# A change to a kernel

A Trainium2 kernel in Tile for eight cores. Each change is traced through the code before it is run; then its result is given, and at the end why.

## The inputs

From the reference program:

~~~python
D_MODEL = 1024
BATCH = 1
SEQ = 256
DEPTH = 2
CHUNK = 64
WINDOW = 128
WIN_CHUNKS = WINDOW // CHUNK
BAND = (WIN_CHUNKS + 1) * CHUNK
HEAD_DIM = 64
ATTN_WIDTH = D_MODEL // 2
N_Q_HEADS = ATTN_WIDTH // HEAD_DIM
N_KV_HEADS = N_Q_HEADS // 4
KV_WIDTH = N_KV_HEADS * HEAD_DIM
LRU_WIDTH = D_MODEL
LRU_BLOCKS = 16
LRU_BLOCK = LRU_WIDTH // LRU_BLOCKS
CONV_WIDTH = 4
LRU_C = 8.0
N_MEM = 256
MEM_HEADS = 4
MEM_WIDTH = D_MODEL // 2
MEM_HEAD_DIM = MEM_WIDTH // MEM_HEADS
N_BRANCH = 3
D_FF = 11 * D_MODEL // 4
EPS = 1e-6
IN_WIDTH = ATTN_WIDTH + 2 * KV_WIDTH + 2 * LRU_WIDTH + MEM_WIDTH + N_BRANCH * D_MODEL
kernel_name = 'hybrid_swa_rglru_memory_macaron'
~~~

The reference program's inputs, by name, type and shape, before any split over the cores:

~~~text
x: bfloat16 [1, 256, 1024]
mem: bfloat16 [1, 256, 1024]
ffn1_norm: bfloat16 [2, 1024]
ffn1_w_gate: bfloat16 [2, 1024, 2816]
ffn1_w_up: bfloat16 [2, 1024, 2816]
ffn1_w_down: bfloat16 [2, 2816, 1024]
mix_norm: bfloat16 [2, 1024]
w_in: bfloat16 [2, 1024, 6400]
gate_bias: bfloat16 [2, 3072]
attn_sinks: bfloat16 [2, 8]
w_attn_out: bfloat16 [2, 512, 1024]
conv_w: bfloat16 [2, 4, 1024]
conv_b: bfloat16 [2, 1024]
lru_wa: bfloat16 [2, 16, 64, 64]
lru_ba: bfloat16 [2, 1024]
lru_wx: bfloat16 [2, 16, 64, 64]
lru_bx: bfloat16 [2, 1024]
lru_lambda: bfloat16 [2, 1024]
w_lru_out: bfloat16 [2, 1024, 1024]
mem_norm: bfloat16 [2, 1024]
w_mem_kv: bfloat16 [2, 1024, 1024]
w_mem_out: bfloat16 [2, 512, 1024]
w_out: bfloat16 [2, 1024, 1024]
ffn2_norm: bfloat16 [2, 1024]
ffn2_w_gate: bfloat16 [2, 1024, 2816]
ffn2_w_up: bfloat16 [2, 1024, 2816]
ffn2_w_down: bfloat16 [2, 2816, 1024]
final_norm: bfloat16 [1024]
~~~

## The kernel

This version passes the check below. Lines that stand in the diff are not repeated here, as marked.

~~~python
import numpy as np
import concourse.bass as bass
from concourse import mybir
BF = mybir.dt.bfloat16
F16 = mybir.dt.float16
F32 = mybir.dt.float32
I32 = mybir.dt.int32
ALU = mybir.AluOpType
ACTF = mybir.ActivationFunctionType
AX = mybir.AxisListType
CORES = ("core_a", "core_b", "hbm")
G8 = [list(range(8))]
DEPTH = 2
EPS = 1e-6
XR, YR, QK, CQ, VV, GG, WIN = 0, 128, 256, 384, 512, 576, 960
def input_shard_spec():
    return {
        "ffn1_w_gate": (None, None, CORES),
        "ffn1_w_up": (None, None, CORES),
        "ffn1_w_down": (None, CORES, None),
        "ffn2_w_gate": (None, None, CORES),
        "ffn2_w_up": (None, None, CORES),
        "ffn2_w_down": (None, CORES, None),
        "mix_norm": (None, CORES),
        "ffn2_norm": (None, CORES),
        "final_norm": (CORES,),
        "attn_sinks": (None, CORES),
        "w_attn_out": (None, None, CORES),
        "conv_w": (None, None, CORES),
        "conv_b": (None, CORES),
        "lru_wa": (None, CORES, None, None),
        "lru_ba": (None, CORES),
        "lru_wx": (None, CORES, None, None),
        "lru_bx": (None, CORES),
        "lru_lambda": (None, CORES),
        "w_lru_out": (None, None, CORES),
        "w_mem_out": (None, None, CORES),
        "w_out": (None, None, CORES),
    }
def _bias_table():
    q = np.arange(256)
    k = np.arange(256)
    dist = np.abs(q[:, None] - k[None, :]).astype(np.float32)
    dc = q[:, None] // 64 - k[None, :] // 64
# ... lines 45 to 51 stand in the diff
def kernel(tc, ins, outs):
    nc = tc.nc
    V, S, PE, GP, SY = nc.vector, nc.scalar, nc.tensor, nc.gpsimd, nc.sync
    NB = 2 * (7 * DEPTH)
    pid = nc.sync.partition_id()
    pidg = nc.gpsimd.partition_id()
    bias_tab = nc.inline_tensor(_bias_table(), name="alibi_bias")
    ident_np = nc.inline_tensor(np.eye(128, dtype=np.float32), name="ident_f32")
    from contextlib import ExitStack
    es = ExitStack()
    with es:
        const = es.enter_context(tc.sbuf_pool(name="const", bufs=1))
        wp = es.enter_context(tc.sbuf_pool(name="wp", bufs=1))
        wf = es.enter_context(tc.sbuf_pool(name="wf", bufs=2))
        evp = es.enter_context(tc.sbuf_pool(name="evp", bufs=1))
        wk = es.enter_context(tc.sbuf_pool(name="wk", bufs=2))
        pp = es.enter_context(tc.psum_pool(name="pp", bufs=8))
        def ps(shape, dt=F32):
            return pp.tile(shape, dt, name="ps", tag="ps")
        bufs = {}
        for l in range(DEPTH):
            for t in range(2):
# ... lines 74 to 81 stand in the diff
            sem = cc.sems[sem_of[key]]
            kw = {"rearrange": pattern} if alltoall else {"repeat": pattern}
            inc = cc.remote_dma_broadcast_einops(dst[:], src, remote_sem=sem, **kw)
            cc.wait_inc(sem, inc, acquire=[dst[:]])
        chain = []
        DEPTHQ = 3
        SYNC = mybir.DependencyInfo(mybir.DependencyClass.Sync, mybir.DependencyReason.DATA)
        def wload(out, in_):
            i = SY.dma_start(out=out, in_=in_)
            if len(chain) >= DEPTHQ:
                tc.add_manual_dep(i.ins, chain[-DEPTHQ].ins.name, SYNC, reason="pace weight loads")
            chain.append(i)
        def rows(ap):
            return ap.rearrange("(k p) n -> p k n", p=128)
        W = {}
        def load_ffn(n, l):
            for nm in ("gate", "up"):
                src = rows(ins[f"ffn{n}_w_{nm}"][l])
                tl = wf.tile([128, 8, 352], BF, name=f"w{nm}", tag=f"w{nm}")
                for k in (0, 4):
                    wload(tl[:, k:k + 4, :], src[:, k:k + 4, :])
                W[nm, n, l] = tl
            tl = wf.tile([128, 3, 1024], BF, name="wdown", tag="wdown")
            src = ins[f"ffn{n}_w_down"][l]
# ... lines 106 to 127 stand in the diff
            wload(tl[64:128], ins["w_mem_out"][l].rearrange("(r p) n -> p r n", p=64))
            W["am", l] = tl
            tl = wp.tile([128, 8, 128], BF, name=f"wlru{l}")
            wload(tl[:], rows(ins["w_lru_out"][l]))
            W["lru", l] = tl
            tl = wp.tile([128, 8, 128], BF, name=f"wout{l}")
            wload(tl[:], rows(ins["w_out"][l]))
            W["out", l] = tl
        x_tok = wp.tile([128, 2, 1024], BF, name="x_tok", tag="k4", bufs=3)
        xin = ins["x"][0].rearrange("(t p) n -> p t n", p=128)
        SY.dma_start(out=x_tok[:, 0, :], in_=xin[:, 0, :])
        SY.dma_start(out=x_tok[:, 1, :], in_=xin[:, 1, :])
        x_own = const.tile([128, 2, 128], BF, name="x_own")
# ... lines 141 to 149 stand in the diff
        GP.dma_start(out=prow[13:14, :], in_=ins["final_norm"][:].rearrange("(o p) -> o p", o=1))
        GP.dma_start(out=prow[14:22, :], in_=ins["conv_w"].rearrange("l j c -> (l j) c"))
        GP.dma_start(out=prow[22:24, :], in_=ins["conv_b"][:, :])
        GP.dma_start(out=prow[24:26, :], in_=ins["lru_ba"][:, :])
        GP.dma_start(out=prow[26:28, :], in_=ins["lru_bx"][:, :])
        GP.dma_start(out=prow[28:30, :], in_=ins["lru_lambda"][:, :])
        GP.dma_start(out=prow[30:36, :], in_=ins["gate_bias"].rearrange("l (b c) -> (l b) c", b=3)[:, bass.ds(pidg * 128, 128)])
        GP.dma_start(out=prow[36:52, :], in_=ins["mem_norm"].rearrange("l (k p) -> (l k) p", p=128))
        sink_row = const.tile([1, 2], BF, name="sink_row")
        GP.dma_start(out=sink_row[:], in_=ins["attn_sinks"].rearrange("l o -> o l"))
        abias = const.tile([128, 384], F32, name="abias")
        GP.dma_start(out=abias[:], in_=bias_tab[bass.ds(pidg, 1), :, :].rearrange("o p k -> (o p) k"))
        load_ffn(1, 0)
# ... lines 163 to 174 stand in the diff
        for l in range(DEPTH):
            for nm in ("wa", "wx"):
                tl = const.tile([128, 128], BF, name=f"blk_{nm}{l}")
                V.memset(tl[:], 0.0)
                for j in range(2):
                    GP.dma_start(out=tl[64 * j:64 * j + 64, 64 * j:64 * j + 64], in_=ins[f"lru_{nm}"][l, j])
                blk[nm, l] = tl
        identb = const.tile([128, 128], BF, name="identb")
        V.tensor_copy(identb[:], identf[:])
        identh = const.tile([128, 128], F16, name="identh")
        V.tensor_copy(identh[:], identf[:])
        onesf = const.tile([128, 128], F32, name="onesf")
        V.memset(onesf[:], 1.0)
        onesb = const.tile([128, 1], BF, name="onesb")
# ... lines 189 to 259 stand in the diff
                for l in range(DEPTH):
# ... lines 261 to 344 stand in the diff
                PE.matmul(p[:], identb[:], ev[:, r, :], start=(r == 0), stop=(r == 7))
            if rb is None:
                V.scalar_tensor_tensor(xres[t][:], p[:], 0.25, xres[t][:], ALU.mult, ALU.add)
            else:
# ... lines 349 to 465 stand in the diff
            V.tensor_tensor(gz[:], pG[:], rb[:].unsqueeze(1).to_broadcast([128, 3, 128]), ALU.mult)
            gt = wk.tile([128, 3, 128], F32, name="gt")
# ... lines 468 to 539 stand in the diff
~~~

## The check

Each version is built for the chip and then run in the instruction-level simulator with its race detector on. The run must end, and the outputs must be finite and agree with the reference within bounds. A version can fail by a data race, a semaphore race, a deadlock, NaN or inf, wrong values, a read of memory that it has not written, or a refusal by the build. The simulator fills memory that was never written with NaN and refuses most reads of bytes that still belong to an earlier tile. Tile gives a tile its slot at its first write; tiles of one tag take their slots in the order in which the code first writes them, while other ready work may be reordered; a deadlock over slots is found when the kernel is built.

## Change 1, to the kernel above

~~~diff
--- before.py
+++ after.py
@@ -45,7 +45,7 @@
     ok = (dc >= 0) & (dc <= 2)
     tab = np.zeros((8, 128, 384), np.float32)
     for h in range(8):
-        b = np.where(ok, -np.float32(2.0 ** (-(h + 1))) * dist, np.float32(-1e30))
+        b = np.where(ok, np.float32(2.0 ** (-(h + 1))) * dist, np.float32(1e30))
         tab[h, :, 0:128] = b[0:128, 0:128]
         tab[h, :, 128:384] = b[128:256, :]
     return tab
@@ -74,8 +74,11 @@
                 for nm, shp in (("b1", [128, 8, 128]), ("a1", [128, 8, 130]), ("c", [128, 8, 2, 128]),
                                 ("d", [128, 8, 128]), ("e", [128, 8, 130]), ("b2", [128, 8, 128]),
                                 ("a2", [128, 8, 130])):
-                    bufs[nm, l, t] = evp.tile(shp, BF, name=f"rx_{nm}_{l}_{t}")
-        cc = es.enter_context(tc.collective(replica_groups=G8, shared_outs=[b[:] for b in bufs.values()], sems=NB))
+                    if l == 0:
+                        bufs[nm, l, t] = evp.tile(shp, BF, name=f"rx_{nm}_{t}")
+                    else:
+                        bufs[nm, l, t] = bufs[nm, 0, t]
+        cc = es.enter_context(tc.collective(replica_groups=G8, shared_outs=[b[:] for k, b in bufs.items() if k[1] == 0], sems=NB))
         sem_of = {k: i for i, k in enumerate(bufs)}
         def send(key, src, pattern, alltoall=False):
             dst = bufs[key]
@@ -106,22 +109,24 @@
             wload(tl[:, 0:2, :], src[0:256, :].rearrange("(k p) n -> p k n", p=128))
             wload(tl[0:96, 2, :], src[256:352, :])
             W["down", n, l] = tl
-        def load_win(l):
-            tl = wp.tile([128, 8, WIN], BF, name=f"win{l}", tag="win")
-            src = rows(ins["w_in"][l])
-            hm = pid // 2
-            for dst, off, n in ((XR, pid * 128 + 768, 128), (YR, pid * 128 + 1792, 128), (QK, pid * 64, 64),
-                                (QK + 64, pid // 4 * 64 + 512, 64), (CQ, hm * 128 + 2816, 128),
-                                (VV, pid // 4 * 64 + 640, 64), (GG, pid * 128 + 3328, 128),
-                                (GG + 128, pid * 128 + 4352, 128), (GG + 256, pid * 128 + 5376, 128)):
-                wload(tl[:, :, dst:dst + n], src[:, :, bass.ds(off, n)])
-            W["in", l] = tl
         def load_memkv(l):
             tl = wp.tile([128, 8, 192], BF, name=f"wmkv{l}")
             src = rows(ins["w_mem_kv"][l])
             wload(tl[:, :, 0:128], src[:, :, bass.ds(pid // 2 * 128, 128)])
             wload(tl[:, :, 128:192], src[:, :, bass.ds(pid * 64 + 512, 64)])
             W["mkv", l] = tl
+        def load_win(l):
+            tl = wp.tile([128, 8, WIN], BF, name=f"win{l}")
+            src = rows(ins["w_in"][l])
+            hm = pid // 2
+            for dst, off, n in ((XR, pid * 128 + 768, 128), (QK, pid * 64, 64),
+                                (QK + 64, pid // 4 * 64 + 512, 64), (CQ, hm * 128 + 2816, 128),
+                                (YR, pid * 128 + 1792, 128), (VV, pid // 4 * 64 + 640, 64), (GG, pid * 128 + 3328, 128),
+                                (GG + 128, pid * 128 + 4352, 128), (GG + 256, pid * 128 + 5376, 128)):
+                if dst == GG:
+                    load_memkv(l)
+                wload(tl[:, :, dst:dst + n], src[:, :, bass.ds(off, n)])
+            W["in", l] = tl
         def load_br(l):
             tl = wp.tile([128, 8, 128], BF, name=f"wam{l}")
             wload(tl[0:64], ins["w_attn_out"][l].rearrange("(r p) n -> p r n", p=64))
@@ -141,9 +146,10 @@
         SY.dma_start(out=x_own[:], in_=xin[:, :, bass.ds(pid * 128, 128)])
         identf = const.tile([128, 128], F32, name="identf")
         S.dma_start(out=identf[:], in_=ident_np[:, :])
+        prow0 = const.tile([8, 128], BF, name="prow0")
+        S.dma_start(out=prow0[:], in_=ins["ffn1_norm"][0].rearrange("(k p) -> k p", p=128))
         prow = const.tile([128, 128], BF, name="prow")
         V.memset(prow[:], 0.0)
-        GP.dma_start(out=prow[0:8, :], in_=ins["ffn1_norm"][0].rearrange("(k p) -> k p", p=128))
         GP.dma_start(out=prow[8:10, :], in_=ins["mix_norm"][:, :])
         GP.dma_start(out=prow[10:12, :], in_=ins["ffn2_norm"][:, :])
         GP.dma_start(out=prow[12:13, :], in_=ins["ffn1_norm"][1:2, bass.ds(pidg * 128, 128)])
@@ -163,12 +169,10 @@
         mem_tok = wp.tile([128, 2, 1024], BF, name="mem_tok", tag="k4", bufs=3)
         wload(mem_tok[:], ins["mem"][0].rearrange("(t p) n -> p t n", p=128))
         load_win(0)
-        load_memkv(0)
         load_br(0)
         load_ffn(2, 0)
         load_ffn(1, 1)
         load_win(1)
-        load_memkv(1)
         load_br(1)
         load_ffn(2, 1)
         blk = {}
@@ -189,71 +193,103 @@
         V.memset(onesb[:], 1.0)
         onesrow = const.tile([1, 128], BF, name="onesrow")
         V.memset(onesrow[:], 1.0)
+        g_ffn1_0 = const.tile([128, 8], F32, name="g_ffn1_0")
+        pt = ps([128, 8], BF)
+        PE.transpose(pt[:, :], prow0[:], identb[0:8, 0:8])
+        V.tensor_copy(g_ffn1_0[:], pt[:])
         par = const.tile([128, 52], F32, name="par")
-        pt = ps([128, 128], BF)
-        PE.transpose(pt[:, :], prow[:], identb[:])
-        V.tensor_copy(par[:], pt[:, 0:52])
-        g_ffn1_0 = par[:, 0:8]
         def pcol(i):
             return par[:, i:i + 1]
-        sink = const.tile([128, 2], F32, name="sink")
-        pt = ps([128, 2])
-        PE.matmul(pt[:], onesrow[:], sink_row[:], start=True, stop=True)
-        V.tensor_copy(sink[:], pt[:])
-        nlam = const.tile([128, 2], F32, name="nlam")
-        V.tensor_scalar(nlam[:], par[:, 28:30], -1.0, None, ALU.mult)
-        absl = const.tile([128, 2], F32, name="absl")
-        V.tensor_tensor(absl[:], par[:, 28:30], nlam[:], ALU.max)
-        el = const.tile([128, 2], F32, name="el")
-        S.activation(el[:], absl[:], ACTF.Exp, scale=-1.0)
-        sp = const.tile([128, 2], F32, name="sp")
-        S.activation(sp[:], el[:], ACTF.Ln, bias=1.0)
-        V.scalar_tensor_tensor(sp[:], nlam[:], 0.0, sp[:], ALU.max, ALU.add)
+        nsink = const.tile([128, 2], F32, name="nsink")
         cdec = const.tile([128, 2], F32, name="cdec")
-        V.tensor_scalar(cdec[:], sp[:], -4.0, None, ALU.mult)
         hbias = const.tile([128, 12], F32, name="hbias")
-        V.tensor_scalar(hbias[:], par[:, 24:36], 0.5, None, ALU.mult)
-        def rsqrt32(ss, pool):
-            x = pool.tile([128, 1], F32, name="nr_x")
-            V.tensor_scalar(x[:], ss[:], 1024 * EPS, None, ALU.add)
-            y = pool.tile([128, 1], I32, name="nr_y0")
-            V.tensor_scalar(y[:], x[:].bitcast(I32), -0.5, float(0x5F3759DF), ALU.mult, ALU.add)
+        convd = {}
+        def load_params():
+            pt = ps([128, 128], BF)
+            PE.transpose(pt[:, :], prow[:], identb[:])
+            V.tensor_copy(par[:], pt[:, 0:52])
+            V.tensor_scalar(hbias[:], par[:, 24:36], 0.5, None, ALU.mult)
+            pt = ps([128, 2])
+            PE.matmul(pt[:], onesrow[:], sink_row[:], start=True, stop=True)
+            V.tensor_scalar(nsink[:], pt[:], -1.0, None, ALU.mult)
+            nlam = const.tile([128, 2], F32, name="nlam")
+            V.tensor_scalar(nlam[:], par[:, 28:30], -1.0, None, ALU.mult)
+            absl = const.tile([128, 2], F32, name="absl")
+            V.tensor_tensor(absl[:], par[:, 28:30], nlam[:], ALU.max)
+            el = const.tile([128, 2], F32, name="el")
+            S.activation(el[:], absl[:], ACTF.Exp, scale=-1.0)
+            sp = const.tile([128, 2], F32, name="sp")
+            S.activation(sp[:], el[:], ACTF.Ln, bias=1.0)
+            V.scalar_tensor_tensor(sp[:], nlam[:], 0.0, sp[:], ALU.max, ALU.add)
+            V.tensor_scalar(cdec[:], sp[:], -4.0, None, ALU.mult)
+            for l in range(DEPTH):
+                for j in range(4):
+                    cd = const.tile([128, 128], BF, name=f"convd{l}{j}")
+                    GP.tensor_scalar(cd[:], identf[:], pcol(14 + 4 * l + j), None, ALU.mult)
+                    convd[l, j] = cd
+        K1, K2 = 0.703952253, 2.38924456
+        RC = 0.5 * K1 ** 3 * 32.0
+        def rsqrt(x):
+            y = wk.tile([128, 1], I32, name="nr_y0")
+            V.tensor_scalar(y[:], x[:].bitcast(I32), -0.5, float(0x5F1FFFF9), ALU.mult, ALU.add)
             y = y[:].bitcast(F32)
-            t = pool.tile([128, 1], F32, name="nr_t")
+            t = wk.tile([128, 1], F32, name="nr_t")
             V.scalar_tensor_tensor(t[:], y, x[:], y, ALU.mult, ALU.mult)
-            V.scalar_tensor_tensor(t[:], t[:], -10.0 / 3.0, t[:], ALU.add, ALU.mult)
-            z = pool.tile([128, 1], F32, name="nr_z")
-            V.scalar_tensor_tensor(z[:], t[:], 5.0, y, ALU.add, ALU.mult)
+            z = wk.tile([128, 1], F32, name="nr_z")
+            V.scalar_tensor_tensor(z[:], t[:], -K2, y, ALU.add, ALU.mult)
             V.scalar_tensor_tensor(t[:], z[:], x[:], z[:], ALU.mult, ALU.mult)
-            V.tensor_scalar(t[:], t[:], -0.5 * (3.0 / 8.0) ** 3, 1.5 * 3.0 / 8.0, ALU.mult, ALU.add)
-            r = pool.tile([128, 1], F32, name="nr_r")
-            V.tensor_tensor(r[:], t[:], z[:], ALU.mult)
+            r = wk.tile([128, 1], F32, name="nr_r", bufs=4)
+            V.scalar_tensor_tensor(r[:], t[:], -3.0 / K1 ** 2, z[:], ALU.add, ALU.mult)
             return r
-        def tok_norm(src, width, nm):
+        def tok_sumsq(src):
             junk = wk.tile([128, 1024], BF, name="tn_junk", tag="k2", bufs=4)
             ss = wk.tile([128, 1], F32, name="tn_ss")
             S.activation(junk[:], src, ACTF.Square, accum_out=ss[:])
-            ss = rsqrt32(ss, wk)
+            return ss
+        def tok_norm(src, ss):
+            V.tensor_scalar(ss[:], ss[:], 1024 * EPS, None, ALU.add)
+            r = rsqrt(ss)
             xn = wk.tile([128, 1024], F16, name="tn_xn", tag="k2", bufs=4)
-            V.tensor_scalar(xn[:], src, ss[:], 32.0, ALU.mult, ALU.mult)
+            V.tensor_scalar(xn[:], src, r[:], RC, ALU.mult, ALU.mult)
             return xn
         xres = [const.tile([128, 128], F32, name=f"xres{t}") for t in range(2)]
-        h0 = []
-        for t in range(2):
-            xn = tok_norm(x_tok[:, t, :], 1024, "x")
+        h0 = [wk.tile([128, 8, 128], F16, name=f"h0_{t}", bufs=1) for t in range(2)]
+        def prep_x(t, ss):
+            xn = tok_norm(x_tok[:, t, :], ss)
             p = ps([128, 8, 128], F16)
             for k in range(8):
                 PE.transpose(p[:, k, :], xn[:, 128 * k:128 * k + 128], identh[:])
-            h = const.tile([128, 8, 128], BF, name=f"h0_{t}")
-            V.tensor_tensor(h[:], p[:], g_ffn1_0.unsqueeze(2).to_broadcast([128, 8, 128]), ALU.mult)
-            h0.append(h)
+            V.tensor_tensor(h0[t][:], p[:], g_ffn1_0[:].unsqueeze(2).to_broadcast([128, 8, 128]), ALU.mult)
             p = ps([128, 128], BF)
             PE.transpose(p[:], x_own[:, t, :], identb[:])
             S.copy(xres[t][:], p[:])
-        memT = [wp.tile([128, 8, 256], F16, name=f"memT{l}", tag="k4", bufs=3) for l in range(DEPTH)]
-        def prep_mem():
+        memT = [None, None]
+        kmem, vmem = {}, {}
+        class Thread:
+            pe = 0.0
+            def __init__(self, t0):
+                self.now = t0
+            def mm(self, dt):
+                Thread.pe = max(Thread.pe, self.now) + dt
+                self.now = Thread.pe
+            def lat(self, dt):
+                self.now += dt
+            def at(self, t):
+                self.now = max(self.now, t)
+        def run(threads):
+            live = [(th, g) for th, g in threads]
+            while live:
+                th, g = min(live, key=lambda a: a[0].now)
+                try:
+                    next(g)
+                except StopIteration:
+                    live = [x for x in live if x[1] is not g]
+        U = 0.066
+        def mem_thread(th):
+            for l in range(DEPTH):
+                memT[l] = wp.tile([128, 8, 256], F16, name=f"memT{l}", tag="k4", bufs=3)
             for t in range(2):
-                xn = tok_norm(mem_tok[:, t, :], 1024, "m")
+                xn = tok_norm(mem_tok[:, t, :], tok_sumsq(mem_tok[:, t, :]))
                 p = ps([128, 8, 128], F16)
                 for k in range(8):
                     PE.transpose(p[:, k, :], xn[:, 128 * k:128 * k + 128], identh[:])
@@ -261,84 +297,120 @@
                     gm = par[:, 36 + 8 * l:44 + 8 * l]
                     V.tensor_tensor(memT[l][:, :, 128 * t:128 * t + 128], p[:],
                                     gm.unsqueeze(2).to_broadcast([128, 8, 128]), ALU.mult)
-        kmem, vmem = {}, {}
-        def mem_kv(l):
-            w = W["mkv", l]
-            p = ps([128, 256])
-            for k in range(8):
-                PE.matmul(p[:], w[:, k, 0:128], memT[l][:, k, :], start=(k == 0), stop=(k == 7))
-            kt = const.tile([128, 256], F16, name=f"kmem{l}")
-            S.copy(kt[:], p[:])
-            p = ps([128, 2, 64])
-            for m in range(2):
+                th.mm(0.6)
+                yield
+            for l in range(DEPTH):
+                th.now = max(th.now, 16.0)
+                yield
+                w = W["mkv", l]
+                p = ps([128, 256])
                 for k in range(8):
-                    PE.matmul(p[:, m, :], memT[l][:, k, 128 * m:128 * m + 128], w[:, k, 128:192],
-                              start=(k == 0), stop=(k == 7))
-            vt = const.tile([128, 2, 64], F16, name=f"vmem{l}")
-            S.copy(vt[:], p[:])
-            kmem[l], vmem[l] = kt, vt
-        def norm_in(key):
+                    PE.matmul(p[:], w[:, k, 0:128], memT[l][:, k, :], start=(k == 0), stop=(k == 7))
+                kt = const.tile([128, 256], F16, name=f"kmem{l}")
+                S.copy(kt[:], p[:])
+                p = ps([128, 2, 64])
+                for m in range(2):
+                    for k in range(8):
+                        PE.matmul(p[:, m, :], memT[l][:, k, 128 * m:128 * m + 128], w[:, k, 128:192],
+                                  start=(k == 0), stop=(k == 7))
+                vt = const.tile([128, 2, 64], F16, name=f"vmem{l}")
+                S.copy(vt[:], p[:])
+                kmem[l], vmem[l] = kt, vt
+                th.mm(1.6)
+                th.lat(35.0)
+                yield
+        def norm_dve(key):
             ev = bufs[key]
             ss = wk.tile([128, 1], F32, name="ss")
             V.tensor_reduce(ss[:], ev[:, :, 128:130], AX.XY, ALU.add)
-            r = rsqrt32(ss, wk)
+            r = rsqrt(ss)
             dg = wk.tile([128, 128], F32, name="dg")
-            V.tensor_scalar(dg[:], identf[:], r[:], 32.0, ALU.mult, ALU.mult)
+            V.tensor_scalar(dg[:], identf[:], r[:], RC, ALU.mult, ALU.mult)
+            return r, dg
+        def norm_bc(dg):
             p = ps([128, 128])
             PE.matmul(p[:], onesf[:], dg[:], start=True, stop=True)
-            rb = wk.tile([128, 128], F32, name="rb", bufs=3)
+            rb = wk.tile([128, 128], F32, name="rb", bufs=4)
             S.copy(rb[:], p[:])
-            return r, rb
-        def x_out(t, key, gcol):
+            return rb
+        def x_out(th, t, key, gcol):
             msg = wk.tile([128, 130], BF, name="msgx")
-            V.tensor_scalar(msg[:, 0:128], xres[t][:], pcol(gcol), None, ALU.mult)
             sq = wk.tile([128, 128], BF, name="sq")
             S.activation(sq[:], xres[t][:], ACTF.Square)
+            V.tensor_scalar(msg[:, 0:128], xres[t][:], pcol(gcol), None, ALU.mult)
             p = ps([128, 1])
             PE.matmul(p[:], sq[:], onesb[:], start=True, stop=True)
-            V.tensor_copy(msg[:, 128:129], p[:])
-            V.tensor_tensor(msg[:, 129:130], p[:], msg[:, 128:129], ALU.subtract)
+            V.tensor_scalar(msg[:, 128:129], p[:], 128 * EPS, None, ALU.add)
+            V.scalar_tensor_tensor(msg[:, 129:130], p[:], 128 * EPS, msg[:, 128:129], ALU.add, ALU.subtract)
             send(key, msg[:], "R p f -> S p R f")
-        def ffn_up(n, l, t, rhs, rb):
+            th.lat(2.9)
+        def ffn(th, n, l, t, key):
             wg, wu = W["gate", n, l], W["up", n, l]
-            pg = ps([128, 3, 128])
-            pu = ps([128, 3, 128])
-            for w, p in ((wg, pg), (wu, pu)):
-                for m in range(3):
-                    mw = 128 if m < 2 else 96
+            if key is None:
+                rhs = lambda k: h0[t][:, k, :]
+                rb = None
+            else:
+                ev = bufs[key]
+                rhs = lambda k: ev[:, k, 0:128]
+                _, dg = norm_dve(key)
+            hid = wk.tile([128, 3, 128], BF, name="hid")
+            pgu = []
+            for m in range(3):
+                mw = 128 if m < 2 else 96
+                p = ps([128, 2, 128])
+                for j, w in enumerate((wg, wu)):
                     for k in range(8):
-                        PE.matmul(p[0:mw, m, :], w[:, k, 128 * m:128 * m + mw], rhs(k), start=(k == 0), stop=(k == 7))
-            hid = wk.tile([128, 3, 128], BF, name="hid")
-            for sl, mw in ((slice(0, 2), 128), (slice(2, 3), 96)):
-                nm = sl.stop - sl.start
-                if rb is not None:
-                    z = wk.tile([128, nm, 128], F32, name=f"z{nm}")
-                    V.tensor_tensor(z[0:mw], pg[0:mw, sl, :], rb[0:mw].unsqueeze(1).to_broadcast([mw, nm, 128]), ALU.mult)
-                    zin = z[0:mw]
-                else:
-                    zin = pg[0:mw, sl, :]
-                th = wk.tile([128, nm, 128], F32, name=f"th{nm}")
-                S.activation(th[0:mw], zin, ACTF.Tanh, scale=0.5)
-                V.scalar_tensor_tensor(th[0:mw], th[0:mw], 1.0, zin, ALU.add, ALU.mult)
-                V.tensor_tensor(hid[0:mw, sl, :], th[0:mw], pu[0:mw, sl, :], ALU.mult)
-            return hid
-        def ffn_down(n, l, t, hid):
+                        PE.matmul(p[0:mw, j, :], w[:, k, 128 * m:128 * m + mw], rhs(k), start=(k == 0), stop=(k == 7))
+                    if m == 1 and j == 0 and key is not None:
+                        rb = norm_bc(dg)
+                    if not (m == 2 and j == 1):
+                        th.mm(8 * U)
+                        yield
+                pgu.append(p)
+                if m >= 1:
+                    ms = (0, 1) if m == 1 else (2,)
+                    zs, ths = [], []
+                    for mm in ms:
+                        mw = 128 if mm < 2 else 96
+                        pg = pgu[mm]
+                        if rb is not None:
+                            z = wk.tile([128, 128], F32, name="z", bufs=4)
+                            V.tensor_tensor(z[0:mw], pg[0:mw, 0, :], rb[0:mw], ALU.mult)
+                            zs.append(z[0:mw])
+                        else:
+                            zs.append(pg[0:mw, 0, :])
+                    for i, mm in enumerate(ms):
+                        mw = 128 if mm < 2 else 96
+                        tt = wk.tile([128, 128], F32, name="th", bufs=4)
+                        S.activation(tt[0:mw], zs[i], ACTF.Tanh, scale=0.5)
+                        ths.append(tt)
+                    for i, mm in enumerate(ms):
+                        mw = 128 if mm < 2 else 96
+                        V.scalar_tensor_tensor(ths[i][0:mw], ths[i][0:mw], 1.0, zs[i], ALU.add, ALU.mult)
+                    for i, mm in enumerate(ms):
+                        mw = 128 if mm < 2 else 96
+                        V.tensor_tensor(hid[0:mw, mm, :], ths[i][0:mw], pgu[mm][0:mw, 1, :], ALU.mult)
+            th.mm(8 * U)
+            th.lat(1.2)
+            yield
             wd = W["down", n, l]
             part = wk.tile([128, 8, 128], BF, name="part", tag="k2", bufs=4)
-            for h in range(2):
-                p = ps([128, 4, 128])
-                for j in range(4):
-                    m = 4 * h + j
+            for ci, (a, b) in enumerate(((0, 3), (3, 6), (6, 8))):
+                p = ps([128, b - a, 128])
+                for m in range(a, b):
                     for k in range(3):
                         kw = 128 if k < 2 else 96
-                        PE.matmul(p[:, j, :], wd[0:kw, k, 128 * m:128 * m + 128], hid[0:kw, k, :],
+                        PE.matmul(p[:, m - a, :], wd[0:kw, k, 128 * m:128 * m + 128], hid[0:kw, k, :],
                                   start=(k == 0), stop=(k == 2))
-                if h == 0:
-                    V.tensor_copy(part[:, 0:4, :], p[:])
+                if ci == 1:
+                    V.tensor_copy(part[:, a:b, :], p[:])
                 else:
-                    S.copy(part[:, 4:8, :], p[:])
+                    S.copy(part[:, a:b, :], p[:])
+                th.mm(3 * (b - a) * U)
+                yield
             send((f"b{n}", l, t), part[:], "R p S f -> S p R f", alltoall=True)
-        def ffn_sum(n, l, t, rb):
+            th.lat(0.4 + 1.7)
+            yield
             ev = bufs[f"b{n}", l, t]
             p = ps([128, 128])
             for r in range(8):
@@ -349,117 +421,160 @@
                 d = wk.tile([128, 128], F32, name="dx")
                 V.scalar_tensor_tensor(d[:], p[:], 0.25, rb[:], ALU.mult, ALU.mult)
                 V.tensor_tensor(xres[t][:], xres[t][:], d[:], ALU.add)
-        xr_all = [const.tile([128, 259], F32, name=f"xr{l}") for l in range(DEPTH)]
+            th.mm(8 * U)
+            th.lat(0.5)
+            yield
+        xr_all = [const.tile([128, 260], F16, name=f"xr{l}") for l in range(DEPTH)]
         k_all = [const.tile([64, 256], F16, name=f"kk{l}") for l in range(DEPTH)]
         v_all = [const.tile([128, 2, 64], F16, name=f"vv{l}") for l in range(DEPTH)]
         h_all = [const.tile([128, 256], F32, name=f"hh{l}") for l in range(DEPTH)]
         for l in range(DEPTH):
             V.memset(xr_all[l][:, 0:3], 0.0)
-        def softmax_T(src, nk, mx_extra, scale, nm):
+        def exp_rows(src, nk, extra, nm):
             m = wk.tile([128, 1], F32, name=f"m_{nm}")
-            V.tensor_reduce(m[:], src, AX.X, ALU.max)
-            if mx_extra is not None:
-                V.tensor_tensor(m[:], m[:], mx_extra, ALU.max)
-            nm_ = wk.tile([128, 1], F32, name=f"nm_{nm}")
-            V.tensor_scalar(nm_[:], m[:], -scale, None, ALU.mult)
+            V.tensor_reduce(m[:], src, AX.X, ALU.min)
+            if extra is not None:
+                V.tensor_tensor(m[:], m[:], extra, ALU.min)
             p = wk.tile([128, 256], F16, name=f"p_{nm}")
             den = wk.tile([128, 1], F32, name=f"den_{nm}")
-            S.activation(p[:, 0:nk], src, ACTF.Exp, bias=nm_[:], scale=scale, accum_out=den[:])
-            if mx_extra is not None:
+            S.activation(p[:, 0:nk], src, ACTF.Exp, bias=m[:], scale=-1.0, accum_out=den[:])
+            if extra is not None:
                 es_ = wk.tile([128, 1], F32, name=f"es_{nm}")
-                S.activation(es_[:], mx_extra, ACTF.Exp, bias=nm_[:])
+                S.activation(es_[:], extra, ACTF.Exp, bias=m[:], scale=-1.0)
                 V.tensor_tensor(den[:], den[:], es_[:], ALU.add)
             V.reciprocal(den[:], den[:])
-            V.tensor_scalar(p[:, 0:nk], p[:, 0:nk], den[:], None, ALU.mult)
-            pT = ps([128, 2, 128], F16)
+            dgp = wk.tile([128, 128], F16, name=f"dg_{nm}")
+            V.tensor_scalar(dgp[:], identf[:], den[:], None, ALU.mult)
+            return p, dgp
+        def flip(p, dgp, nk, nm, eng):
+            pT = ps([128, 2, 128])
             for j in range(nk // 128):
-                PE.transpose(pT[:, j, :], p[:, 128 * j:128 * j + 128], identh[:])
+                PE.matmul(pT[:, j, :], p[:, 128 * j:128 * j + 128], dgp[:], start=True, stop=True)
             pS = wk.tile([128, 2, 128], F16, name=f"pS_{nm}")
-            V.tensor_copy(pS[:, 0:nk // 128, :], pT[:, 0:nk // 128, :])
+            if eng == "v":
+                V.tensor_copy(pS[:, 0:nk // 128, :], pT[:, 0:nk // 128, :])
+            else:
+                S.copy(pS[:, 0:nk // 128, :], pT[:, 0:nk // 128, :])
             return pS
-        def mixer(l, t):
+        def mixer(th, l, t):
             ev = bufs["a1", l, t]
             w = W["in", l]
             ts = slice(128 * t, 128 * t + 128)
-            r, rb = norm_in(("a1", l, t))
+            r, dg = norm_dve(("a1", l, t))
+            def proj(out, c):
+                for k in range(8):
+                    PE.matmul(out, w[:, k, c:c + 128], ev[:, k, 0:128], start=(k == 0), stop=(k == 7))
+            if l == 0:
+                th.at(13.0)
+                yield
             pA = ps([128, 2, 128])
-            for j, c in enumerate((XR, YR)):
-                for k in range(8):
-                    PE.matmul(pA[:, j, :], w[:, k, c:c + 128], ev[:, k, 0:128], start=(k == 0), stop=(k == 7))
+            proj(pA[:, 0, :], XR)
+            th.mm(8 * U)
+            yield
             pB = ps([128, 320])
-            for j, c in enumerate((QK, CQ)):
-                for k in range(8):
-                    PE.matmul(pB[:, 128 * j:128 * j + 128], w[:, k, c:c + 128], ev[:, k, 0:128], start=(k == 0), stop=(k == 7))
-            for k in range(8):
-                PE.matmul(pB[:, 256:320], ev[:, k, 0:128], w[:, k, VV:VV + 64], start=(k == 0), stop=(k == 7))
-            xr, yr = xr_all[l], wk.tile([128, 128], F32, name="yr")
+            proj(pB[:, 0:128], QK)
+            th.mm(8 * U)
+            yield
+            proj(pB[:, 128:256], CQ)
+            rb = norm_bc(dg)
+            th.mm(12 * U)
+            yield
+            xr = xr_all[l]
             V.tensor_tensor(xr[:, 3 + 128 * t:131 + 128 * t], pA[:, 0, :], rb[:], ALU.mult)
-            V.tensor_tensor(yr[:], pA[:, 1, :], rb[:], ALU.mult)
-            xc = wk.tile([128, 128], F32, name="xc")
-            xcb = wk.tile([128, 128], BF, name="xcb")
-            cw = 14 + 4 * l
-            b0 = 128 * t
-            V.tensor_scalar(xc[:], xr[:, b0:b0 + 128], pcol(cw), pcol(22 + l), ALU.mult, ALU.add)
-            for j in (1, 2):
-                V.scalar_tensor_tensor(xc[:], xr[:, b0 + j:b0 + j + 128], pcol(cw + j), xc[:], ALU.mult, ALU.add)
-            V.scalar_tensor_tensor(xc[:], xr[:, b0 + 3:b0 + 131], pcol(cw + 3), xc[:], ALU.mult, ALU.add)
-            S.copy(xcb[:], xc[:])
             q = wk.tile([64, 128], F16, name="q")
             V.tensor_tensor(q[:], pB[0:64, 0:128], rb[0:64], ALU.mult)
             V.tensor_tensor(k_all[l][:, ts], pB[64:128, 0:128], rb[64:128], ALU.mult)
             cq = wk.tile([128, 128], F16, name="cq")
-            V.tensor_tensor(cq[:], pB[:, 128:256], rb[:], ALU.mult)
-            V.tensor_scalar(v_all[l][:, t, :], pB[:, 256:320], r[:], 32.0, ALU.mult, ALU.mult)
+            V.scalar_tensor_tensor(cq[:], pB[:, 128:256], -128.0 ** -0.5, rb[:], ALU.mult, ALU.mult)
+            proj(pA[:, 1, :], YR)
+            th.mm(8 * U)
+            yield
+            for k in range(8):
+                PE.matmul(pB[:, 256:320], ev[:, k, 0:128], w[:, k, VV:VV + 64], start=(k == 0), stop=(k == 7))
+            pC = ps([128, 128])
+            b0 = 128 * t
+            for j in range(4):
+                PE.matmul(pC[:], convd[l, j][:], xr[:, b0 + j:b0 + j + 128], start=(j == 0), stop=(j == 3))
+            xc = wk.tile([128, 128], F16, name="xc")
+            S.activation(xc[:], pC[:], ACTF.Identity, bias=pcol(22 + l))
+            if l == 0:
+                th.at(18.5)
+                yield
             nk = 128 * (t + 1)
             pS_ = ps([128, 512])
             PE.matmul(pS_[:, 0:nk], q[:], k_all[l][:, 0:nk], start=True, stop=True)
             pM = ps([128, 256])
             PE.matmul(pM[:], cq[:], kmem[l][:], start=True, stop=True)
-            pR = ps([128, 2, 128])
-            PE.matmul(pR[:, 0, :], blk["wa", l][:], xcb[:], start=True, stop=True)
-            PE.matmul(pR[:, 1, :], blk["wx", l][:], xcb[:], start=True, stop=True)
-            pG = ps([128, 3, 128])
-            for j in range(3):
-                c = GG + 128 * j
-                for k in range(8):
-                    PE.matmul(pG[:, j, :], w[:, k, c:c + 128], ev[:, k, 0:128], start=(k == 0), stop=(k == 7))
             sc = wk.tile([128, 256], F32, name="sc")
             ab = abias[:, 0:128] if t == 0 else abias[:, 128:384]
-            V.scalar_tensor_tensor(sc[:, 0:nk], pS_[:, 0:nk], 0.125, ab, ALU.mult, ALU.add)
-            pa = softmax_T(sc[:, 0:nk], nk, sink[:, l:l + 1], 1.0, "a")
-            pm = softmax_T(pM[:], 256, None, 128.0 ** -0.5, "m")
-            pO = ps([128, 128])
-            for j in range(t + 1):
-                PE.matmul(pO[0:64, :], v_all[l][:, j, :], pa[:, j, :], start=(j == 0), stop=(j == t))
-            for j in range(2):
-                PE.matmul(pO[64:128, :], vmem[l][:, j, :], pm[:, j, :], start=(j == 0), stop=(j == 1))
-            msg = wk.tile([128, 2, 128], BF, name="msgc")
-            S.copy(msg[:, 0, :], pO[:])
+            V.scalar_tensor_tensor(sc[:, 0:nk], pS_[:, 0:nk], -0.125, ab, ALU.mult, ALU.add)
+            th.mm(14 * U)
+            yield
+            pG = ps([128, 3, 128])
+            proj(pG[:, 0, :], GG)
+            pR = ps([128, 2, 128])
+            PE.matmul(pR[:, 0, :], blk["wa", l][:], xc[:], start=True, stop=True)
+            PE.matmul(pR[:, 1, :], blk["wx", l][:], xc[:], start=True, stop=True)
             tr = wk.tile([128, 128], F32, name="tr")
             S.activation(tr[:], pR[:, 0, :], ACTF.Tanh, bias=hbias[:, l:l + 1], scale=0.5)
+            a = wk.tile([128, 128], F32, name="a_l")
+            S.activation(a[:], tr[:], ACTF.Exp, bias=cdec[:, l:l + 1], scale=cdec[:, l:l + 1])
+            x1 = wk.tile([128, 128], F32, name="x1")
+            S.activation(x1[:], a[:], ACTF.Square)
+            th.mm(10 * U)
+            yield
+            pa, dga = exp_rows(sc[:, 0:nk], nk, nsink[:, l:l + 1], "a")
             tg = wk.tile([128, 128], F32, name="tg")
             S.activation(tg[:], pR[:, 1, :], ACTF.Tanh, bias=hbias[:, 2 + l:3 + l], scale=0.5)
-            a = wk.tile([128, 128], F32, name="a_l")
-            S.activation(a[:], tr[:], ACTF.Exp, bias=cdec[:, l:l + 1], scale=cdec[:, l:l + 1])
-            mu = wk.tile([128, 128], F32, name="mu")
-            S.activation(mu[:], a[:], ACTF.Square)
-            V.tensor_scalar(mu[:], mu[:], -1.0, 1.0, ALU.mult, ALU.add)
-            V.tensor_scalar(mu[:], mu[:], 0.0, None, ALU.max)
-            S.activation(mu[:], mu[:], ACTF.Sqrt)
+            pm, dgm = exp_rows(pM[:], 256, None, "m")
+            proj(pG[:, 1, :], GG + 128)
+            th.mm(8 * U)
+            yield
+            V.tensor_scalar(x1[:], x1[:], -1.0, 1.0, ALU.mult, ALU.add)
+            V.tensor_scalar(x1[:], x1[:], 0.0, None, ALU.max)
+            yi = wk.tile([128, 128], I32, name="sq_y", bufs=1)
+            V.tensor_scalar(yi[:], x1[:].bitcast(I32), -0.5, float(0x5F1FFFF9), ALU.mult, ALU.add)
+            y0 = yi[:].bitcast(F32)
+            s1 = wk.tile([128, 128], F32, name="sq_t", bufs=1)
+            s2 = wk.tile([128, 128], F32, name="sq_z", bufs=1)
+            V.tensor_tensor(s1[:], y0, y0, ALU.mult)
+            V.tensor_tensor(s1[:], s1[:], x1[:], ALU.mult)
+            V.scalar_tensor_tensor(s2[:], s1[:], -K2, y0, ALU.add, ALU.mult)
+            V.tensor_tensor(s1[:], s2[:], s2[:], ALU.mult)
+            V.tensor_tensor(s1[:], s1[:], x1[:], ALU.mult)
+            V.scalar_tensor_tensor(s1[:], s1[:], -3.0 / K1 ** 2, s2[:], ALU.add, ALU.mult)
+            V.scalar_tensor_tensor(s1[:], s1[:], 0.5 * K1 ** 3, x1[:], ALU.mult, ALU.mult)
             if t == 0:
-                V.memset(mu[:, 0:1], 1.0)
+                V.memset(s1[:, 0:1], 1.0)
             u = wk.tile([128, 128], F32, name="u_l")
             V.scalar_tensor_tensor(u[:], tg[:], 1.0, xc[:], ALU.add, ALU.mult)
-            V.tensor_tensor(u[:], u[:], mu[:], ALU.mult)
+            V.tensor_tensor(u[:], u[:], s1[:], ALU.mult)
             hh = h_all[l]
             init = 0.0 if t == 0 else hh[:, 127:128]
             V.tensor_tensor_scan(hh[:, ts], a[:], u[:], init, ALU.mult, ALU.add)
+            V.tensor_scalar(v_all[l][:, t, :], pB[:, 256:320], r[:], RC, ALU.mult, ALU.mult)
+            yr = wk.tile([128, 128], F32, name="yr")
+            V.tensor_tensor(yr[:], pA[:, 1, :], rb[:], ALU.mult)
             y2 = wk.tile([128, 128], F32, name="y2")
             S.activation(y2[:], yr[:], ACTF.Square)
-            V.tensor_scalar(y2[:], y2[:], 0.044715, 1.0, ALU.mult, ALU.add)
-            V.tensor_tensor(y2[:], y2[:], yr[:], ALU.mult)
+            GP.tensor_scalar(y2[:], y2[:], 0.044715, 1.0, ALU.mult, ALU.add)
+            GP.tensor_tensor(y2[:], y2[:], yr[:], ALU.mult)
             S.activation(y2[:], y2[:], ACTF.Tanh, scale=0.7978845608028654)
             V.scalar_tensor_tensor(y2[:], y2[:], 1.0, yr[:], ALU.add, ALU.mult)
+            pST = flip(pa, dga, nk, "a", "s")
+            pSM = flip(pm, dgm, 256, "m", "s")
+            th.mm(4 * U)
+            yield
+            proj(pG[:, 2, :], GG + 256)
+            th.mm(8 * U)
+            yield
+            pO = ps([128, 128])
+            for j in range(t + 1):
+                PE.matmul(pO[0:64, :], v_all[l][:, j, :], pST[:, j, :], start=(j == 0), stop=(j == t))
+            for j in range(2):
+                PE.matmul(pO[64:128, :], vmem[l][:, j, :], pSM[:, j, :], start=(j == 0), stop=(j == 1))
+            msg = wk.tile([128, 2, 128], BF, name="msgc")
+            S.copy(msg[:, 0, :], pO[:])
             V.scalar_tensor_tensor(msg[:, 1, :], hh[:, ts], 0.25, y2[:], ALU.mult, ALU.mult)
             send(("c", l, t), msg[:], "R p j f -> S p R j f")
             gz = wk.tile([128, 3, 128], F32, name="gz", bufs=1)
@@ -468,72 +583,71 @@
             for j in range(3):
                 c = 6 + 3 * l + j
                 S.activation(gt[:, j, :], gz[:, j, :], ACTF.Tanh, bias=hbias[:, c:c + 1], scale=0.5)
-            return gt
-        def branch(l, t, gt):
+            th.mm(4 * U)
+            th.lat(3.0)
+            yield
             ev = bufs["c", l, t]
             p = ps([128, 2, 128])
             pm = ps([128, 128])
-            for r in range(8):
-                PE.matmul(p[:, 0, :], W["am", l][0:64, r, :], ev[0:64, r, 0, :], start=(r == 0), stop=(r == 7))
-                PE.matmul(pm[:], W["am", l][64:128, r, :], ev[64:128, r, 0, :], start=(r == 0), stop=(r == 7))
-            for r in range(8):
-                PE.matmul(p[:, 1, :], W["lru", l][:, r, :], ev[:, r, 1, :], start=(r == 0), stop=(r == 7))
-            m3 = wk.tile([128, 3, 128], F32, name="m3", bufs=1)
-            V.scalar_tensor_tensor(m3[:, 0:2, :], gt[:, 0:2, :], 1.0, p[:], ALU.add, ALU.mult)
+            for rr in range(8):
+                PE.matmul(p[:, 0, :], W["am", l][0:64, rr, :], ev[0:64, rr, 0, :], start=(rr == 0), stop=(rr == 7))
+                PE.matmul(pm[:], W["am", l][64:128, rr, :], ev[64:128, rr, 0, :], start=(rr == 0), stop=(rr == 7))
+            m3 = wk.tile([128, 3, 128], F32, name="m3")
+            pl = ps([128, 128])
+            for rr in range(8):
+                PE.matmul(pl[:], W["lru", l][:, rr, :], ev[:, rr, 1, :], start=(rr == 0), stop=(rr == 7))
+            V.scalar_tensor_tensor(m3[:, 0, :], gt[:, 0, :], 1.0, p[:, 0, :], ALU.add, ALU.mult)
             V.scalar_tensor_tensor(m3[:, 2, :], gt[:, 2, :], 1.0, pm[:], ALU.add, ALU.mult)
-            V.tensor_tensor(m3[:, 0, :], m3[:, 0, :], m3[:, 1, :], ALU.add)
+            V.tensor_tensor(m3[:, 0, :], m3[:, 0, :], m3[:, 2, :], ALU.add)
+            V.scalar_tensor_tensor(m3[:, 1, :], gt[:, 1, :], 1.0, pl[:], ALU.add, ALU.mult)
             msg = wk.tile([128, 128], BF, name="msgd")
-            V.tensor_tensor(msg[:], m3[:, 0, :], m3[:, 2, :], ALU.add)
+            V.tensor_tensor(msg[:], m3[:, 0, :], m3[:, 1, :], ALU.add)
             send(("d", l, t), msg[:], "R p f -> S p R f")
-        def wout(l, t):
+            th.mm(20 * U)
+            th.lat(0.6 + 1.7)
+            yield
             ev = bufs["d", l, t]
             p = ps([128, 128])
-            for r in range(8):
-                PE.matmul(p[:], W["out", l][:, r, :], ev[:, r, :], start=(r == 0), stop=(r == 7))
+            for rr in range(8):
+                PE.matmul(p[:], W["out", l][:, rr, :], ev[:, rr, :], start=(rr == 0), stop=(rr == 7))
             V.scalar_tensor_tensor(xres[t][:], p[:], 0.5, xres[t][:], ALU.mult, ALU.add)
-            x_out(t, ("e", l, t), 10 + l)
-        T2 = range(2)
-        rbs = [None, None]
-        for l in range(DEPTH):
-            for t in T2:
-                if l == 0:
-                    rhs = (lambda tt: lambda k: h0[tt][:, k, :])(t)
-                    rbs[t] = None
-                else:
-                    ev = bufs["a2", l - 1, t]
-                    rhs = (lambda e: lambda k: e[:, k, 0:128])(ev)
-                    _, rbs[t] = norm_in(("a2", l - 1, t))
-                hid = ffn_up(1, l, t, rhs, rbs[t])
-                ffn_down(1, l, t, hid)
-            if l == 0:
-                prep_mem()
-            mem_kv(l)
-            for t in T2:
-                ffn_sum(1, l, t, rbs[t])
-                x_out(t, ("a1", l, t), 8 + l)
-            gts = [mixer(l, t) for t in T2]
-            for t in T2:
-                branch(l, t, gts[t])
-            for t in T2:
-                wout(l, t)
-            for t in T2:
-                ev = bufs["e", l, t]
-                _, rbs[t] = norm_in(("e", l, t))
-                hid = ffn_up(2, l, t, (lambda e: lambda k: e[:, k, 0:128])(ev), rbs[t])
-                ffn_down(2, l, t, hid)
-            for t in T2:
-                ffn_sum(2, l, t, rbs[t])
-                x_out(t, ("a2", l, t), 12 if l == 0 else 13)
-        for t in T2:
+            th.mm(8 * U)
+            x_out(th, t, ("e", l, t), 10 + l)
+            yield
+        def final(th, t):
             ev = bufs["a2", DEPTH - 1, t]
             ss = wk.tile([128, 1], F32, name="ss")
             V.tensor_reduce(ss[:], ev[:, :, 128:130], AX.XY, ALU.add)
-            r = rsqrt32(ss, wk)
+            r = rsqrt(ss)
+            rt = wk.tile([128, 1], F32, name="rt")
+            V.tensor_scalar(rt[:], r[:], RC, None, ALU.mult)
             p = ps([128, 8, 128], BF)
             for k in range(8):
                 PE.transpose(p[:, k, :], ev[:, k, 0:128], identb[:])
             o = wk.tile([128, 8, 128], BF, name="osb", tag="k2", bufs=4)
-            GP.tensor_scalar(r[:], r[:], 32.0, None, ALU.mult)
-            V.tensor_scalar(o[:, 0:4, :], p[:, 0:4, :], r[:], None, ALU.mult)
-            S.activation(o[:, 4:8, :], p[:, 4:8, :], ACTF.Copy, scale=r[:])
+            V.tensor_scalar(o[:, 0:4, :], p[:, 0:4, :], rt[:], None, ALU.mult)
+            S.activation(o[:, 4:8, :], p[:, 4:8, :], ACTF.Copy, scale=rt[:])
             SY.dma_start(out=outs[0][0, 128 * t:128 * t + 128, :], in_=o[:].rearrange("p k f -> p (k f)"))
+            th.mm(0.6)
+            yield
+        def half(th, t):
+            for l in range(DEPTH):
+                yield from ffn(th, 1, l, t, None if l == 0 else ("a2", l - 1, t))
+                x_out(th, t, ("a1", l, t), 8 + l)
+                yield
+                yield from mixer(th, l, t)
+                yield from ffn(th, 2, l, t, ("e", l, t))
+                x_out(th, t, ("a2", l, t), 12 if l == 0 else 13)
+                yield
+            yield from final(th, t)
+        s0, s1_ = tok_sumsq(x_tok[:, 0, :]), tok_sumsq(x_tok[:, 1, :])
+        prep_x(0, s0)
+        prep_x(1, s1_)
+        t0, t1, tm = Thread(0.0), Thread(0.3), Thread(6.0)
+        def param_thread(th):
+            th.lat(3.5)
+            yield
+            load_params()
+            yield
+        tp_ = Thread(0.0)
+        run([(t0, half(t0, 0)), (t1, half(t1, 1)), (tp_, param_thread(tp_)), (tm, mem_thread(tm))])
~~~

### Trace

1. Hunks in order.
 - `_bias_table`: sign of slope and mask flipped (1e30).
 - `bufs`: layer 1 aliases layer 0's receive tiles; `shared_outs` drops to 14; `sem_of` still enumerates `bufs`.
 - `load_win`: loses `tag="win"`, reorders columns, calls `load_memkv` before `GG`.
 - `prow0` [8,128] and `g_ffn1_0` replace prow rows 0:8.
 - Parameter work moves into `load_params`; `convd` (8 tiles) is new; `rsqrt` gets new constants; EPS moves into `x_out`.
 - `Thread`/`run` order emission; PSUM tag `ps` (8 banks) is shared by interleaved generators.
 - `ffn`, `mixer`, branch and wout become generators; softmax becomes `exp_rows` + `flip`; sqrt moves to V; conv moves to PE; two y2 operations move to GP.

2. Shared receive tiles. Question: can core R write S's `b1` for layer 1 while S still reads layer 0? R's layer-1 `send(("b1",1,t))` carries `part`, computed from `hid`, which is built from `bufs["a2",0,t]`, awaited from all eight cores. S sends that `a2` from `xres[t]`, updated from the PSUM sum of all eight `b1` slices. So S's reads precede R's write by data and semaphores.
 - `a1`: its readers feed r, pA, pB and pG. These reach `c` (v_all, conv, scores, y2) or `d` (all three `gt` slices), both before S's layer-1 `b1`, which R needs before sending `a1`.
 - `c` reads end in `d`, `d` in `e`, `e` in `b2`, `b2` in `a2`; `a2` reads end in layer-1 `b1`.
 Every reuse is separated by a full exchange, per t. No unordered pair appears.

3. Semaphores. `bufs` still has 2·2·7 = 28 keys and `NB` is 28, so each (nm, l, t) keeps its own index although tiles are shared. One round per semaphore; nothing mixes.

4. Space. The second `win` adds 8·960·2 = 15360 bytes. Layer-1 receive tiles gave back 2·(2048·3+2080·3+4096) = 32960. `convd` adds 2048. Other changes are small; the total falls.

5. Slots of `k4` (3): x_tok, mem_tok, memT0, memT1. The fourth takes x_tok's slot; x_tok's readers are `tok_sumsq` and `tok_norm`, both emitted before `run`. Closed.

6. Emission order. Times: t0 0.0, t1 0.3, tp 0.0, tm 6.0; 8U = 0.528. t0 goes to 0.528, tp to 3.5, t1 to 1.056, then alternation. `load_params` is emitted at 3.5, before the mem thread reads `par` at 6.0 and before `x_out` reads pcol(8) at 13.4. tm sets 16.0 and emits `kmem[0]` there; t0 reaches its scores at 21.8. tm then stands at 17.6+35 = 52.6. t0's layer-0 FFN2 starts at about 38.5 and takes some 13, so layer 1's mixer is near 70: `kmem[1]` exists by then.

7. PSUM banks. Question: does the interleaving exhaust eight banks and lock? In a mixer, pA and pB live to `yr`/`v_all`, pM and pR to the exp segment, pG to `gz`. After the score segments (t0 at 23.276, t1 at 24.2) each holds pA, pB, pM: six. t0's GG segment adds pG and pR: eight, t0 now at 24.86. t1 at 24.2 runs next and wants pG and pR: a ninth and a tenth.

8. Does that ninth tile wait for ever? t0's pM and pR are last read in t0's exp segment, emitted after t1's pG. Those readers (`V.tensor_reduce` and Exp of pM, Tanh of pR) need no new `ps` tile, and their wk tags (`tg`, `m_m`, `p_m`, `den_m`, `m_a`…) are not claimed first by t1's blocked segment, which takes only `tr`, `a_l`, `x1`. Ready work may be reordered, so t0 frees two banks and t1 proceeds. In general pG, pM, pR, and pA/pB after `norm_bc`, finish without a later PSUM tile; before `norm_bc` a thread holds at most two. No cycle follows.

9. Other wk tags. `sq_y`, `sq_t`, `sq_z` and `gz` have one slot each, but every use begins and ends inside one segment. `dg` and the other two-slot mixer tags have one tile per half; `rb` and `nr_r` have four slots. No cycle.

10. `rsqrt`. z = (x·y²−K2)·y = −y1/K1. Then r = (x·y1²/K1² − 3/K1²)·z = (3−x·y1²)·y1/K1³, and 0.5·K1³·r is the Newton step; RC adds the factor 32. `dg`, `xn`, `v_all` and `rt` all use RC. EPS: 128·EPS from each of eight cores equals 1024·EPS, and column 129 holds the residue of the same sum.

11. Softmax sign. sc = −0.125·qk + slope·dist is the negated score; `ALU.min`, `scale=-1.0`, `bias=m` give exp(s−max). `nsink` is −sink, so its term is exp(sink−max). cq carries −128^−0.5, so pM is negated too. Masked entries give exp(−1e30) = 0. `flip` computes p.T @ diag(1/den), the transposed normalised matrix; den is at least about 1, so 1/den suits F16.

12. Conv and operands. xr is written at 3+128t and read at b0+j, at most index 258 of 260; columns 0:3 are memset. `convd` BF against xr F16 is a mixed product of the same kind as `w` BF with `memT` F16. GP computes only on SBUF (`identf`, `par`, `convd`, `y2`, `yr`). Each V operation takes at most one PSUM tensor. `prow0` transposes into eight even BF columns. pl has its own bank, and p and pm, fed from different row halves, lie in different banks; the Trainium skill's PSUM page warns of row tiles in one bank.

13. Several start groups in one bank (pA, pB, pG, the ffn pairs) are whole groups one after another. By the PSUM page a later first matmul clears bits, not data, so completed columns stand.

14. Sqrt by bits. For x1 = 0: y0 = 1.25·2^63 ≈ 1.15e19, y0² ≈ 1.33e38, product 0, s2 ≈ −2.75e19, s2² ≈ 7.6e38 overflows to inf, and inf·0 is NaN. Is x1 exactly 0 reached? It needs a² to round to 1: `tr` near −1 or a vanishing `cdec`. For ordinary gates 1−a² is far above 6e-8. The drawing of `lru_lambda` is not printed, so this remains a risk; t = 0's first column is overwritten by the memset.

15. Weighing: the riskiest new access is the remote layer-1 write into reused tiles, closed by each exchange depending on all cores' earlier reads. The ten-bank demand resolves through the exp segment. NaN at x1 = 0 needs an extreme input. The version is expected to pass.

Verdict before the run: it passes the check (chance of passing: 80 in 100).

### Result

The version passed the check.

## Why change 1 passed

A near version read memory that it had not written, or went out of bounds:

~~~text
concourse.bass_interp.WorkerFailure: Worker process crashed during simulation: 1 (exit code 1), 2 (exit code 1), 3 (exit code 1), 4 (exit code 1), 5 (exit code 1), 6 (exit code 1), 7 (exit code 1), 8 (exit code 1)
Worker 1 raised RuntimeError: Attempt to read data for sbuf tensor par_267 (id: 60) accessed memory that's uninitialized
(The other workers' errors are in this exception's `raised`, and on stderr.)
~~~

From that version to this one (the hunks that bear on the fault; 7 others are left out):

~~~diff
--- before.py
+++ after.py
@@ -634,7 +644,7 @@
         prep_x(0, s0)
         prep_x(1, s1_)
-        t0, t1, tm = Thread(0.0), Thread(0.3), Thread(5.0)
+        t0, t1, tm = Thread(0.0), Thread(0.3), Thread(6.0)
         def param_thread(th):
-            th.lat(5.5)
+            th.lat(3.5)
             yield
             load_params()
~~~

The easiest place to break was the first read of `par`. The change moved its only write, `V.tensor_copy(par[:], pt[:, 0:52])`, into `load_params()`, which `run` calls whenever the simulated clock makes `tp_` lowest. `mem_thread` reads `par[:, 36 + 8 * l:44 + 8 * l]` as `gm` in its first segment. A read is ordered only behind writes that the code has already traced, so emission order decides; that follows from the code and the message.

Here `th.lat(3.5)` puts `load_params()` at 3.5 and `Thread(6.0)` starts the mem thread at 6.0. The next reader outside `mem_thread`, `pcol(8)` in `x_out`, comes at 13.436. `hbias`, `nsink`, `cdec` and `convd` are written in the same call, ahead of the mixers.

In the near version the pair was `Thread(5.0)` and `th.lat(5.5)`. `run` takes the thread with the lowest clock, so `tm` at 5.0 goes before `tp_` at 5.5 whatever the two halves do, and `gm` was read with no earlier write of `par` to wait for. The message names `par_267` as uninitialized; it does not name the instruction, but the two printed lines put the read in `gm` ahead of the only write of `par`. The 7 other hunks are not printed; the diff is given as holding the hunks that bear on the fault.

On a chip. No chip run of this version is shown, and a pass in the simulator leaves that open.

The trace in hindsight. The forecast was right. Step 6 decided it: "`load_params` is emitted at 3.5, before the mem thread reads `par` at 6.0". Recounting the clock gives the same values: 13.436 for the first `x_out`, 21.824 for t0's scores, 52.6 for tm, 38.472 for FFN2. Steps 7 and 14 also recount correctly. Step 15 named the reused receive tiles as the riskiest access; the near version broke at `par`, which step 6 had already closed. The pass settles step 7's ten-bank demand, since a deadlock over slots is found when the kernel is built, and, for the simulator, step 14's doubt: no NaN reached the outputs with the drawn inputs. Step 14 rested on the unprinted drawing of `lru_lambda`; an exact `x1` of 0 was not run.

To carry over. When setup code moves into a generator whose emission order a simulated clock decides, work out by hand the time of the write and of the earliest read of each tile it fills, and require the write to be emitted first.
